# A change to a kernel

A Trainium2 kernel in raw Bass. Each change is traced through the code before it is run; then its result is given, and at the end why.

## The inputs

From the reference program:

~~~python
D_MODEL = 1024
BATCH = 1
SEQ = 1024
DEPTH = 2
DEC_BATCH = 8
DEC_SEQ = 4
PAST_LEN = 2048
PAGE_SIZE = 128
N_EVEN = (DEPTH + 1) // 2
N_ODD = DEPTH // 2
W_CONV = D_MODEL // 2
CONV_WIDTH = 31
N_HEADS = 8
HEAD_DIM = 64
KV_HEADS = 2
GROUP = N_HEADS // KV_HEADS
W_ATTN = N_HEADS * HEAD_DIM
KV_W = 2 * KV_HEADS * HEAD_DIM
CMP_STRIDE = 16
CMP_BLOCK = 2 * CMP_STRIDE
SEL_BLOCK = 64
N_SEL = 16
WINDOW = 512
Q_BLOCK = 128
W_POOL = D_MODEL
POOL_WINDOWS = (2, 4, 8, 16)
N_POOL_GROUPS = 4
POOL_GROUP_W = W_POOL // N_POOL_GROUPS
POOL_MAX = 16
LN_EPS = 1e-5
NEG_INF = -1e30
SEL_FORCE = 1e9
DEEPNORM_ALPHA = (2 * DEPTH) ** 0.25
DEEPNORM_BETA = (8 * DEPTH) ** -0.25
EVEN_SPLITS = (W_CONV, W_CONV, W_CONV, W_ATTN, KV_W, KV_W, KV_W, 3 * N_HEADS, W_ATTN)
E_IN = 3 * W_CONV + 2 * W_ATTN + 3 * KV_W + 3 * N_HEADS
kernel_name = 'hybrid_conv_nsa_pool_decoder_step'
~~~

The reference program's inputs, by name, type and shape:

~~~text
x_prompt: float32 [1, 1024, 1024]
x_sample: float32 [8, 4, 1024]
cache_kv_cmp: float32 [1, 160, 128, 2, 2, 64]
cache_kv_sel: float32 [1, 160, 128, 2, 2, 64]
state_win_kv: float32 [1, 8, 512, 2, 2, 64]
state_conv: float32 [1, 8, 30, 512]
state_pool: float32 [1, 8, 15, 1024]
page_table: int32 [8, 16]
w_in_even: float32 [1, 1024, 3352]
w_cmp: float32 [1, 32, 2, 2, 64]
conv_w: float32 [1, 31, 512]
conv_b: float32 [1, 512]
conv_ln_g: float32 [1, 512]
conv_ln_b: float32 [1, 512]
w_out_even: float32 [1, 1024, 1024]
w_in_odd: float32 [1, 1024, 2048]
w_pool_grp: float32 [1, 4, 256, 256]
pool_scale: float32 [1, 1024]
w_out_odd: float32 [1, 1024, 1024]
ln_g: float32 [2, 1024]
ln_b: float32 [2, 1024]
~~~

## The kernel

This version passes the check below. Parts that the changes do not touch are left out, as marked.

~~~python
from contextlib import ExitStack
import numpy as np
import concourse.bass as bass
from concourse import mybir
F32 = mybir.dt.float32
F32R = mybir.dt.float32r
BF16 = mybir.dt.bfloat16
I32 = mybir.dt.int32
ALU = mybir.AluOpType
ACT = mybir.ActivationFunctionType
AX = mybir.AxisListType.X
P = 128
D = 1024
SEQ = 1024
DB, DS = 8, 4
NSAMP = DB * DS
T = SEQ + NSAMP
CH = T // 3
KT = D // P
# ... lines 20 to 24 left out
PAST, PAGE = 2048, 128
# ... lines 26 to 30 left out
NBLK = PAST // SELB
NFREE = NBLK - 2
NPICK = 16 - 3
WIN = 512
# ... lines 35 to 43 left out
VW = PMAX - 1 + SEQ
VS = PMAX - 1 + DS
# ... lines 46 to 56 left out
def program(nc, x_prompt, x_sample, cache_kv_cmp, cache_kv_sel, state_win_kv, state_conv, state_pool, page_table,
# ... lines 58 to 61 left out
    with ctx:
# ... lines 63 to 72 left out
        PS = ctx.enter_context(nc.psum_tensor("PS", [P, 8, 512], F32))
# ... lines 74 to 76 left out
        Q = at("Q", [P, 4, T], F32, 67584)
# ... lines 78 to 113 left out
        STAT = const("STAT", [P, 48])
# ... lines 115 to 117 left out
        CWT = SM[:, 0:136].rearrange("p (i k) -> p i k", i=4)
# ... lines 119 to 151 left out
        TM = at("TM", [P, NTT, 768], F32, 164832)
        def values_copied(eng):
            eng.wait_ge(s_tma, 3)
            eng.wait_ge(s_tmv, 2)
# ... lines 156 to 184 left out
        def sp_program(sp):
# ... lines 186 to 219 left out
            for t in range(DS):
                sp.dma_start(gate_dram[:, :, t, :], GTOK[t:NSAMP:DS, 8, :].rearrange("p (g c) -> p g c", c=3)).then_inc(s_gd, 16)
            sp.wait_ge(s_gd, 16 * DS)
            for a in range(2):
                sp.dma_start(GR[:, a, :], gate_dram[4 * a:4 * a + 4].rearrange("b g t c -> (b g t) c")).then_inc(s_gr, 16)
# ... lines 225 to 241 left out
        def low(eng, m):
            n = width(m)
            eng.wait_ge(s_wh, m + 1)
            eng.tensor_tensor(WL[:, m % 2, :, 0:n], WRAW[:, m % 2, :, 0:n], WH[:, m % 2, :, 0:n].bitcast(F32),
                              ALU.subtract).then_inc(s_wl, 1)
        def pool_program(po):
            k = [0]
            def link(ins):
                k[0] += 1
                ins.then_inc(s_pool, 1)
                po.wait_ge(s_pool, k[0])
# ... lines 253 to 262 left out
            def gather(n):
# ... lines 264 to 291 left out
            for i in range(4):
                po.wait_ge(s_ys, i + 1)
                po.tensor_tensor(Y[:, i, :], Y[:, i, :], AG[i][:, :], ALU.mult).then_inc(s_ya, 1)
# ... lines 295 to 299 left out
        def act_program(act):
# ... lines 301 to 363 left out
            def deviation(c):
                act.wait_ge(s_sqr, 4 * c + 4)
                act.activation(RSTD[:, c, :], PS[:, LN_BANK[1][c], 0:CH], ACT.Sqrt, bias=EPSC[:, :]).then_inc(s_stdc, 1)
# ... lines 367 to 380 left out
            for m in range(NM + 1):
# ... lines 382 to 384 left out
                if m in (3, 4, 6, 8):
                    i = (3, 4, 6, 8).index(m)
                    act.wait_ge(s_u, i + 1)
                    act.activation(Y[:, i, 0:SEQ], U[:, i, 0:SEQ], ACT.Identity, bias=CWT[:, i, CW:CW + 1],
                                   scale=CWT[:, i, 0:1]).then_inc(s_tap0, 1)
# ... lines 390 to 395 left out
                elif m == 20:
                    act.wait_ge(s_ut, 1)
                    act.activation(UROW[0:CW - 1, 0, :], PS[0:CW - 1, 6, :], ACT.Copy).then_inc(s_ue, 1)
                    act.activation(UROW[:, 1, :], PS[0:NSAMP, 7, :], ACT.Copy).then_inc(s_ue, 1)
# ... lines 400 to 402 left out
                elif m == 23:
                    act.wait_ge(s_gt, 1)
                    act.activation(GTOK[:, 0:8, :], PS[:, 7, 0:192].rearrange("p (t g) -> p t g", g=24), ACT.Copy)
                    act.activation(GTOK[0:NSAMP, 8, :], PS[0:NSAMP, 7, 192:216], ACT.Copy).then_inc(s_gtok, 1)
# ... lines 407 to 425 left out
            act.activation(TM[0:NSAMP, 8, 384:768], PS[0:NSAMP, 7, 0:384], ACT.Copy).then_inc(s_tma, 1)
            act_late(act)
        def dve_program(v):
            k = [0]
            def link(ins):
                k[0] += 1
                ins.then_inc(s_dve, 1)
                v.wait_ge(s_dve, k[0])
# ... lines 434 to 479 left out
            def compress_prompt():
                v.wait_ge(s_ev, 2 + M_KV + 2)
                for x in range(2):
# ... lines 483 to 489 left out
                    v.tensor_tensor(KCT[:, x, 0:NCP], AB[:, 0:NCP], AB[:, 65:128], ALU.add).then_inc(s_kct, 1)
# ... lines 491 to 509 left out
            TAPS = [(pair, t, i) for pair in range(2) for t in range(1, CW) for i in (2 * pair, 2 * pair + 1)]
            done = [0]
            def taps(n):
                for c in range(done[0], min(done[0] + n, len(TAPS))):
                    pair, t, i = TAPS[c]
# ... lines 515 to 519 left out
                    v.scalar_tensor_tensor(dst, src, CWT[:, i, t:t + 1], dst, ALU.mult, ALU.add).then_inc(s_cv, 1)
# ... lines 521 to 550 left out
            for c in range(3):
# ... lines 552 to 554 left out
                for i in range(4):
                    v.tensor_tensor(Y[:, i, cols], Y[:, i, cols], RSTD[:, c, :], ALU.mult).then_inc(s_yn, 1)
# ... lines 557 to 560 left out
        def pe_program(pe):
# ... lines 562 to 703 left out
            for n in range(5):
                if n == 4:
                    pe.wait_ge(s_stdc, 3)
                    for j, x in enumerate((3, 4, 5)):
                        ins = pe.transpose(PS[0:NSAMP, 7, j * P:j * P + P], KV[:, x, SEQ:T], ident[:, :])
# ... lines 709 to 717 left out
        (s_sc, s_nm, s_exp, s_rc, s_scl, s_tpt, s_pted, s_ptea, s_pv, s_om, s_oh, s_ol) = sems(
            "s_sc", "s_nm", "s_exp", "s_rc", "s_scl", "s_tpt", "s_pted", "s_ptea", "s_pv", "s_om", "s_oh", "s_ol")
# ... lines 720 to 725 left out
        NMX, DEN, RCP = (STAT[:, 12 * i:12 * i + 12] for i in range(3))
        CMPB, SELBR, WINB = 0, 1, 2
        UNITS = [(qt, gp, br) for qt in range(SEQ // P) for gp in range(2) for br in (SELBR, WINB, CMPB)]
        NP = 2 * len(UNITS)
        NO = 2 * (SEQ // P)
        QBD = at("QBD", [P, DB, 32], F32, 122496)
        SE = at("SE", [P, 64], F32, 124320)
        GR = STAT[:, 36:42].rearrange("p (a c) -> p a c", a=2)
        TCOL = SE[:, 6:7]
        C4 = SE[:, 7:11]
# ... lines 736 to 741 stand in the diff
        LOW = at("LOW", [P, 8], F32, 125376)
        GSM = at("GSM", [P, P], F32, 192480)
        LT = at("LT", [P, NFREE, NFREE], F32, 114048)
        RG = at("RG", [P, NFREE, NFREE], F32, 192480)
        RE = at("RE", [P, NFREE, NFREE], F32, 196096)
        RING = at("RING", [P, 2, 4096], F32, 126720)
        KTS = at("KTS", [P, 2, 512], F32, 114048)
        SS = at("SS", [P, PAST + NSAMP], F32, 192480)
        SW = at("SW", [P, WIN + NSAMP], F32, 200800)
# ... lines 751 to 753 left out
        M32, CNT, SCR = (TM[:, 2 * i:2 * i + 2, 256:288] for i in range(3))
        def window(b):
            return TM[:, 4 * (b % 2):4 * (b % 2) + 4, 0:256]
        (s_qbd, s_gr, s_wc0, s_wc1, s_cnm, s_cex, s_pcn, s_pcg, s_rank, s_snm, s_eex, s_ern, s_esc, s_pvb, s_lt,
         s_gsm2, s_xf, s_xe) = sems(
            "s_qbd", "s_gr", "s_wc0", "s_wc1", "s_cnm", "s_cex", "s_pcn", "s_pcg", "s_rank", "s_snm", "s_eex",
            "s_ern", "s_esc", "s_pvb", "s_lt", "s_gsm2", "s_xf", "s_xe")
        s_wc = [s_wc0, s_wc1]
        s_ring = sems("s_ring0", "s_ring1")
        def key_tiles(u):
            qt, _, br = UNITS[u]
            return {SELBR: list(range(qt + 1)), WINB: list(range(max(0, qt - 4), qt + 1)), CMPB: [0]}[br]
        def nkeys(u):
            return NCP if UNITS[u][2] == CMPB else P * len(key_tiles(u))
        def banks_each(u):
            return -(-nkeys(u) // 512)
        def probs(u, x, k0, n):
            return {SELBR: PRS, WINB: PRW, CMPB: PRC}[UNITS[u][2]][:, x, k0:k0 + n]
        def mask_of(u):
            qt, _, br = UNITS[u]
            n = nkeys(u)
            if br == CMPB:
                return mask_cmp[:, 56 - 8 * qt:56 - 8 * qt + NCP]
# ... lines 777 to 864 stand in the diff
            n = banks_each(j // 4)
            nxt = (nxt + n - 1) // n * n % NB
            row_waits.append(max(holder.get(nxt + i, -1) for i in range(n)))
            row_bank.append(nxt)
# ... lines 869 to 894 stand in the diff
                    v, rows = {SELBR: (TM[:, kt, 384 + hb:384 + hb + HD], P), WINB: (TM[:, kt, 640 + hb:640 + hb + HD], P),
                               CMPB: (VC[0:NCP, hb:hb + HD], NCP)}[br]
# ... lines 897 to 906 stand in the diff
            def sample(x):
                if x[0] == "csc":
                    pe.wait_ge(s_qbd, 1)
                    pe.wait_ge(s_kcts, 1)
                    for b in range(DB):
                        ins = pe.matmul(PS[rows_of(b), 7, b // 4 * P:b // 4 * P + NCS], QBD[:, b, :], KCTS[:, b, 0:NCS],
                                        start=True, stop=True)
                    ins.then_inc(s_xf, 1)
                elif x[0] == "gs":
# ... lines 916 to 921 left out
                elif x[0] == "pct":
# ... lines 923 to 927 left out
                elif x[0] == "kt":
                    _, b, i = x
# ... lines 930 to 949 left out
                elif x[0] == "pt":
                    _, gi, i = x
                    r = grp_rows(gi)
                    bank7_free(x)
                    pe.wait_ge(s_esc, 2 * gi + (2 if i == 2 else 1))
                    if i < 2:
                        for c in range(8):
                            ins = pe.transpose(PS[:, 7, 64 * c:64 * c + 64], SS[r, (8 * i + c) * P:(8 * i + c + 1) * P], ident[r, r])
                    else:
                        for c in range(4):
                            pe.transpose(PS[:, 7, 64 * c:64 * c + 64], SW[r, c * P:c * P + P], ident[r, r])
                        pe.transpose(PS[0:NSAMP, 7, 256:320], SS[r, PAST:PAST + NSAMP], ident[r, r])
                        ins = pe.transpose(PS[0:NSAMP, 7, 320:384], SW[r, WIN:WIN + NSAMP], ident[r, r])
                    ins.then_inc(s_xf, 1)
                elif x[0] == "pv":
                    _, gi, part = x
                    if part == 0:
                        bank7_free(("pv", gi, PV_PARTS - 1))
                    terms = []
                    for n in range(23):
                        for b in (2 * gi, 2 * gi + 1):
# ... lines 971 to 975 left out
                            elif n < 22:
                                v0 = 384 + 256 * (n - 20)
                                p, w = PTN[:, n - 20, c0:c0 + 32], TM[0:NSAMP, 8, v0:v0 + P]
                            else:
                                p, w = PTC[0:NCS, b // 4, rows_of(b)], VCN[0:NCS, b, :]
                            terms.append((n, b, p, w))
                    for n, b, p, w in terms[12 * part:12 * part + 12]:
                        ins = pe.matmul(PS[rows_of(b), 7, 0:P], p, w, start=(n == 0), stop=(n == 22))
                    if part == PV_PARTS - 1:
                        ins.then_inc(s_pvb, 1)
                elif x[0] == "ot":
# ... lines 987 to 994 stand in the diff
                    u = p // 2
                    qt, gp, br = UNITS[u]
                    g = 2 * gp + p % 2
                    k0, nk = P * key_tiles(u)[0], nkeys(u)
                    for b in range(0, nk, 512):
                        w = min(512, nk - b)
                        for h in range(2):
                            hb, j = HD * h, 2 * p + h
                            if b == 0 and row_waits[j] >= 0:
                                pe.wait_ge(s_exp, row_waits[j] + 1)
                            keys = {SELBR: KV[hb:hb + HD, 2, :], WINB: KV[hb:hb + HD, 4, :], CMPB: KCT[hb:hb + HD, 0, :]}[br]
                            ins = pe.matmul(PS[:, row_bank[j] + b // 512, 0:w], Q[hb:hb + HD, g, tok(qt)],
# ... lines 1007 to 1015 stand in the diff
                        pe.wait_ge(*evac_count(t - 2))
                    for h in range(2):
                        for gl in range(2):
# ... lines 1019 to 1031 stand in the diff
            rows = NCP if UNITS[u][2] == CMPB else P
# ... lines 1033 to 1047 stand in the diff
                    for a in range(2):
# ... lines 1049 to 1060 stand in the diff
                    if x[0] == "pct":
                        ins = copy(PTC[:, :, :], PS[:, 7, 0:2 * P].rearrange("p (a r) -> p a r", a=2))
                    elif x[0] == "kt":
                        act.wait_ge(s_rank, 2)
                        ins = copy(KTS[:, x[1] % 2, :], PS[:, 7, :])
                    elif x[2] < 2:
                        ins = copy(PTS[:, 8 * x[2]:8 * x[2] + 8, :], PS[:, 7, :].rearrange("p (j r) -> p j r", j=8))
                    else:
# ... lines 1069 to 1080 stand in the diff
            def recip(p):
                c = stat(p, 0)
                d = DEN[:, c:c + 2]
                v.wait_ge(s_exp, 2 * p + 2)
                if UNITS[p // 2][2] == CMPB:
                    link(v.tensor_scalar(d, d, 1e-30, None, ALU.max))
                v.reciprocal(RCP[:, c:c + 2], d).then_inc(s_rc, 1)
            def lowest(out, in0, mask, acc):
                return v.tensor_tensor_reduce(out=out, in0=in0, in1=mask, scale=-SCALE, scalar=1e27, op0=ALU.add, op1=ALU.min,
                                              accum_out=acc)
            def sample(x):
                if x[0] == "cmax":
                    v.wait_ge(s_xf, filled[("csc",)])
                    v.memset(PC[:, :, NCS:P], 0.0)
                    for a in range(2):
                        ins = v.tensor_reduce(EMX[:, a:a + 1], PS[:, 7, a * P:a * P + NCS], AX, ALU.max)
                    link(ins)
                    v.tensor_scalar(ENM[:, 0:2], EMX[:, 0:2], -SCALE, None, ALU.mult).then_inc(s_cnm, 1)
                elif x[0] == "cnorm":
                    for a in range(2):
                        v.wait_ge(s_cex, a + 1)
                        link(v.reciprocal(ERC[:, a:a + 1], EDN[:, a:a + 1]))
                        v.tensor_scalar(PC[:, a, 0:NCS], PC[:, a, 0:NCS], ERC[:, a:a + 1], None, ALU.mult).then_inc(s_pcn, 1)
                elif x == ("take", ("gs",)):
                    v.wait_ge(s_gr, 32)
                    link(v.memset(M32[:, :, :], 0.0))
                    v.wait_ge(s_xf, filled[("gs",)])
                    for a in range(2):
                        ins = v.tensor_reduce(SCR[:, a, :], PS[:, 7, a * P:a * P + P].rearrange("p (k e) -> p k e", e=4)[:, :, 0:3],
                                              AX, ALU.add)
                    ins.then_inc(s_xe, 1)
                    for a in range(2):
                        v.tensor_scalar(PC[:, a, :], PC[:, a, :], GR[:, a, 0:1], None, ALU.mult).then_inc(s_pcg, 1)
                    v.wait_ge(s_pcg, 2)
                elif x[0] == "rank":
                    _, a, n = x
                    me = SCR[:, a, 1:1 + NFREE].unsqueeze(2).to_broadcast([P, NFREE, NFREE])
                    other = SCR[:, a, 1:1 + NFREE].unsqueeze(1).to_broadcast([P, NFREE, NFREE])
# ... lines 1119 to 1130 stand in the diff
                        v.wait_ge(s_rank, a + 1)
                elif x[0] == "low":
                    gi = x[1]
                    r = grp_rows(gi)
                    v.wait_ge(*emptied(("new", gi)))
                    v.tensor_reduce(ENM[r, 2:3], LOW[r, 0:5], AX, ALU.min)
# ... lines 1137 to 1143 stand in the diff
                    gi = x[1]
                    r, a = grp_rows(gi), gi // 2
                    if x[0] == "pv":
                        v.wait_ge(s_pvb, gi + 1)
                        v.tensor_copy(OS[r, a, :], PS[r, 7, 0:P]).then_inc(s_xe, 1)
                        return
                    v.wait_ge(s_xf, filled[x] - len([y for y in BANK7[:filled[x]] if y[0] == "pv"]))
                    if x[0] == "sc" and x[2] < 4:
                        i = x[2]
                        lowest(SS[r, i * 512:i * 512 + 512].rearrange("p (j n) -> p j n", j=4),
                               PS[r, 7, :].rearrange("p (j n) -> p j n", j=4),
                               M128[r, a, :].unsqueeze(1).to_broadcast([64, 4, P]), LOW[r, i:i + 1]).then_inc(s_xe, 1)
                    elif x[0] == "sc":
                        oldest = PS[r, 7, :].rearrange("p (k n) -> p k n", k=4)[:, :, 0]
                        link(v.tensor_tensor(oldest, oldest, WM4[r, :], ALU.add))
                        lowest(SW[r, 0:WIN], PS[r, 7, :], MASKC[r, 0:WIN], LOW[r, 5:6]).then_inc(s_xe, 1)
                    elif x[0] == "new":
                        lowest(SS[r, PAST:], PS[r, 7, 0:NSAMP], NEWM[r, a, :], LOW[r, 4:5])
                        lowest(SW[r, WIN:], PS[r, 7, NSAMP:2 * NSAMP], NEWM[r, a, :], LOW[r, 6:7]).then_inc(s_xe, 1)
                    else:
                        a = x[1]
                        for h in range(2):
                            hb = HD * h
                            o = BG[hb:hb + HD, :, SEQ + 16 * a:SEQ + 16 * a + 16].rearrange("p g (b t) -> p b g t", t=DS)
                            src = PS[hb:hb + HD, 7, 0:P].rearrange("p (b h g t) -> p b h g t", b=4, h=2, g=GROUP)[:, :, h]
# ... lines 1169 to 1188 stand in the diff
                        .then_inc(s_om, 1)
                elif ev[0] == "H":
# ... lines 1191 to 1196 stand in the diff
                    sample(ev)
            v.wait_ge(s_om, NO)
            v.wait_ge(*emptied(BANK7[-1]))
            v.sem_inc(s_done_attn, 1)
        (s_masks,) = sems("s_masks")
        def pool_masks(po, link):
            po.wait_ge(s_urow, 16 * (1 + DB))
            link(po.memset(MASKC[:, :], 0.0))
            link(po.affine_select(out=MASKC[:, SEQ - P:SEQ], in_=MASKC[:, SEQ - P:SEQ], compare_op=ALU.is_ge, fill=NEG, base=0,
                                  pattern=[[-1, P]], channel_multiplier=1))
            link(po.memset(MASKW[:, :], 0.0))
            link(po.affine_select(out=MASKW[:, 0:P], in_=MASKW[:, 0:P], compare_op=ALU.is_ge, fill=NEG, base=-1,
                                  pattern=[[1, P]], channel_multiplier=-1))
            link(po.affine_select(out=MASKW[:, WIN:WIN + P], in_=MASKW[:, WIN:WIN + P], compare_op=ALU.is_ge, fill=NEG, base=0,
# ... lines 1211 to 1214 left out
            for g in range(GROUP):
                link(po.affine_select(out=GSM[:, :].rearrange("p (a g t) -> p a g t", g=GROUP, t=DS),
                                      in_=GSM[:, :].rearrange("p (a g t) -> p a g t", g=GROUP, t=DS),
                                      compare_op=ALU.not_equal, fill=1.0, base=-DS * g,
                                      pattern=[[-16, 8], [0, GROUP], [-1, DS]], channel_multiplier=1))
            po.sem_inc(s_gsm2, 1)
        def pool_attention(po, link):
            def gather(b):
                po.indirect_dma_start(out=RING[:, b % 2, :], out_offset=None, in_=sel_chunks,
# ... lines 1224 to 1230 stand in the diff
                    u = p // 2
                    qt, gp, br = UNITS[u]
                    po.wait_ge(s_rc, p + 1)
                    for h in range(2):
                        c = (GROUP * h + 2 * gp + p % 2) * 3 + br
                        x = probs(u, 2 * (p % 2) + h, 0, nkeys(u))
# ... lines 1237 to 1250 stand in the diff
                    if ev[1]:
                        po.wait_ge(s_pvb, ev[1])
                    else:
                        po.wait_ge(s_al, 4)
                    for b in (2 * ev[1], 2 * ev[1] + 1):
                        gather(b)
# ... lines 1257 to 1261 left out
        def dve_queries(v, link):
            v.wait_ge(s_tmt, 5)
            link(v.memset(QBD[:, :, :], 0.0))
            for h in range(2):
                hb = HD * h
                ins = v.tensor_copy(QBD[hb:hb + HD, :, 16 * h:16 * h + 16].rearrange("p b (g t) -> p b g t", g=GROUP),
                                    Q[hb:hb + HD, :, SEQ:T].rearrange("p g (b t) -> p b g t", t=DS))
            ins.then_inc(s_qbd, 1)
        def dve_prep(v, link):
# ... lines 1271 to 1274 left out
            v.tensor_scalar(WM4, C4, TCOL, NEG, ALU.is_le, ALU.mult)
            link(v.tensor_scalar(NM4, C4, TCOL, NEG, ALU.is_gt, ALU.mult))
            new = NEWM[:, :, :].rearrange("p a (b t) -> p (a b) t", t=DS)
            link(v.tensor_tensor(new, new, NM4.unsqueeze(1).to_broadcast([P, 2 * DB, DS]), ALU.add))
        (s_iota,) = sems("s_iota")
        def pool_prep(po, link):
# ... lines 1281 to 1283 left out
            new = NEWM[:, :, :].rearrange("p a (b t) -> p a b t", t=DS)
# ... lines 1285 to 1290 left out
            po.affine_select(out=LT[:, :, :], in_=LT[:, :, :], compare_op=ALU.is_ge, fill=0.0, base=-1,
                             pattern=[[1, NFREE], [-1, NFREE]], channel_multiplier=0).then_inc(s_lt, 1)
        def act_join(act):
            act.wait_ge(s_sc, 2 * NP)
# ... lines 1295 to 1300 left out
        def dve_join(v):
            def low(tt):
# ... lines 1303 to 1315 left out
        R = [at("R0", [P, 3, D], F32, 134144), at("R1", [P, 3, D], F32, 139520)]
# ... lines 1317 to 1320 left out
        OUT = dict(zip(names, sems(*[f"s_o_{n}" for n in names])))
        LEFT = dict(wor0=48, wor1=48, wor2=48, wor3=48, woh=KT, wol=KT // 2, gb=32, xr0=16 * 5, xr1=16 * 4, y=NTT, res=NTT, var=NTT, std=NTT,
                    aff=NTT, xt=0, xh=0, xl=0, st0=48, st1=48, st2=48)
        def wait_out(eng, layer, name, value):
            eng.wait_ge(OUT[name], value + (LEFT[name] if layer else 0))
        def wait_wol(eng, layer, kk):
            if layer:
                wait_out(eng, 1, "wol", kk + 1)
            else:
                eng.wait_ge(OUT[("wol", "wod")[kk % 2]], kk // 2 + 1)
# ... lines 1331 to 1366 left out
        def sp_out_tiles(sp, layer):
            s = OUT
            for tt in range(NTT):
# ... lines 1370 to 1374 left out
                sp.dma_start(RES_OUT[layer](tt), R[layer][0:n, tt % 3, :]).then_inc(s[f"st{tt % 3}"], 16)
# ... lines 1376 to 1448 left out
        def dve_out(v, link, layer):
            s = OUT
            def low(tt):
# ... lines 1452 to 1457 left out
            for tt in range(NTT):
# ... lines 1459 to 1474 left out
                v.tensor_scalar(st[:, 14:15], st[:, 13:14], EPS, None, ALU.add).then_inc(s["var"], 1)
# ... lines 1476 to 1480 left out
                v.scalar_tensor_tensor(r, r, st[:, 15:16], GB[0:n, 1, :], ALU.mult, ALU.add).then_inc(s["aff"], 1)
            if layer == 0:
                v.memset(V[:, :, 0:PMAX - 1], 0.0).then_inc(s_hist, 1)
# ... lines 1484 to 1504 left out
        V = at("V", [P, KT, VW + DB * VS], F32, 67584)
# ... lines 1506 to 1552 left out
        def pe_mixer(pe):
# ... lines 1554 to 1570 left out
            def two(pair):
                for slot in range(2):
                    pe.wait_ge(s_wl2, pair * 2 + (slot + 1))
                    pe.wait_ge(s_ev2, pair * 2 + (slot + 1))
# ... lines 1575 to 1610 left out
        def act_mixer(act):
# ... lines 1612 to 1619 left out
            for m in range(NM2):
# ... lines 1621 to 1641 left out
                if m == VLAST_AFTER + 2:
# ... lines 1643 to 1646 left out
                    for ct in range(2):
                        act.activation(D0H[:, ct, 0:SEQ], V[:, ct, PMAX - 1:VW], ACT.Copy)
                        act.activation(D0H[:, ct, SEQ:T].rearrange("p (b t) -> p b t", b=DB),
                                       samples(V[:, ct, VW:])[:, :, PMAX - 1:VS], ACT.Copy).then_inc(s_d0h, 1)
            for ct in range(2, KT):
                act.wait_ge(s_d, ct + 1)
                act.activation(XH[:, ct, 0:SEQ], V[:, ct, PMAX - 1:VW], ACT.Copy)
                act.activation(XH[:, ct, SEQ:T].rearrange("p (b t) -> p b t", b=DB),
                               samples(V[:, ct, VW:])[:, :, PMAX - 1:VS], ACT.Copy).then_inc(s_dh, 1)
# ... lines 1656 to 1672 left out
        def dve_mixer(v, link):
# ... lines 1674 to 1687 left out
            for ct in range(KT):
# ... lines 1689 to 1692 left out
                v.tensor_copy(VLAST[:, ct, 15:47].rearrange("p (b t) -> p b t", b=DB),
                              samples(V[:, ct, VW:])[:, :, PMAX - 1:VS]).then_inc(s_vl, 1)
# ... lines 1695 to 1710 left out
            v.tensor_copy(VROW[:, 1, :], flat(PS[0:NSAMP, 6:8, :])).then_inc(s_ve, 1)
            for ct in range(2):
                v.wait_ge(s_d0h, ct + 1)
                v.tensor_tensor(D0L[:, ct, 0:SEQ], V[:, ct, PMAX - 1:VW], D0H[:, ct, 0:SEQ].bitcast(F32), ALU.subtract)
                v.tensor_tensor(D0L[:, ct, SEQ:T].rearrange("p (b t) -> p b t", b=DB),
                                samples(V[:, ct, VW:])[:, :, PMAX - 1:VS],
                                D0H[:, ct, SEQ:T].bitcast(F32).rearrange("p (b t) -> p b t", b=DB), ALU.subtract).then_inc(s_d0l, 1)
            v.wait_ge(s_mm2, NM2)
            v.sem_inc(s_d, KT)
            for ct in range(2, KT):
                v.wait_ge(s_dh, ct - 1)
                v.tensor_tensor(XL[:, ct, 0:SEQ], V[:, ct, PMAX - 1:VW], XHf[:, ct, 0:SEQ], ALU.subtract)
                v.tensor_tensor(XL[:, ct, SEQ:T].rearrange("p (b t) -> p b t", b=DB),
                                samples(V[:, ct, VW:])[:, :, PMAX - 1:VS],
                                XHf[:, ct, SEQ:T].rearrange("p (b t) -> p b t", b=DB), ALU.subtract).then_inc(s_dl, 1)
            for ct in range(KT + 2):
                if ct < KT:
                    v.wait_ge(s_gm, ct + 1)
                    gt = GT[:, ct, :].rearrange("p (a c) -> p a c", a=3)
                    v.scalar_tensor_tensor(gt, PS[:, 3 * (ct % 2):3 * (ct % 2) + 3, 0:CH], PSC[:, ct:ct + 1], gt, ALU.mult,
                                           ALU.mult).then_inc(s_ge, 1)
# ... lines 1732 to 1747 left out
            pool_out_weights(po, 0)
            pool_mixer_weights(po)
            pool_out_weights(po, 1)
        def act_late(act):
            act_attention(act)
            act_join(act)
# ... lines 1754 to 1760 stand in the diff
            dve_mixer(v, link)
            dve_out(v, link, 1)
        def pe_late(pe):
            pe_attention(pe)
            pe.wait_ge(s_done_attn, 1)
            pe_out(pe, 0)
# ... lines 1767 to 1770 left out
        def _(sp):
            sp_program(sp)
        @block.gpsimd
        def _(po):
            pool_program(po)
        @block.scalar
        def _(act):
            act_program(act)
        @block.vector
        def _(v):
            dve_program(v)
        @block.tensor
        def _(pe):
# ... lines 1784 to 1790 left out
def kernel(**inputs):
# ... lines 1792 to 1795 left out
    for name in _INS:
        a = np.ascontiguousarray(inputs[name])
        arrays["in_" + name] = a
        args.append(nc.dram_tensor("in_" + name, a.shape, mybir.dt.from_np(a.dtype), kind="ExternalInput").ap())
    for i, shape in enumerate(_OUTS):
        args.append(nc.dram_tensor(f"out_{i}", shape, F32, kind="ExternalOutput").ap())
# ... lines 1802 to 1804 left out
~~~

## The check

Each version is built for the chip and then run in the instruction-level simulator with its race detector on. The run must end, and the outputs must be finite and agree with the reference within bounds. A version can fail by a data race, a semaphore race, a deadlock, NaN or inf, wrong values, a read of memory that it has not written, or a refusal by the build. The simulator fills memory that was never written with NaN and refuses most reads of bytes that still belong to an earlier tile.

## Change 1, to the kernel above

~~~diff
--- before.py
+++ after.py
@@ -736,6 +736,7 @@
         NM4 = SE[:, 11:15]
         WM4 = SE[:, 15:19]
         EMX, ENM, EDN, ERC = (SE[:, 27 + 4 * i:31 + 4 * i] for i in range(4))
+        EDN2 = SE[:, 44:45]
         TI = at("TI", [P, 8], I32, 124320 + 256)
         NEWM = at("NEWM", [P, 2, NSAMP], F32, 124608)
         PTN = at("PTN", [NSAMP, 2, 64], F32, 124864)
@@ -777,88 +778,6 @@
             if br == WINB and qt >= 4:
                 return MASKW[:, :]
             return MASKC[:, SEQ - n:SEQ]
-        PV_PARTS = 4
-        SAMPLE = [(("csc",), 6000, 1600), (("cmax",), 0, 0), (("cexp",), 0, 0), (("cnorm",), 0, 0),
-                   (("gs",), 4000, 600), (("take", ("gs",)), 0, 0), (("pct",), 1500, 300), (("take", ("pct",)), 0, 0)]
-        SAMPLE += [(("rank", a, n), 2000, 0) for a in range(2) for n in range(3)]
-        for gi in range(4):
-            for i in range(5):
-                for b in (2 * gi, 2 * gi + 1):
-                    first = i == 0 and b == 2 * gi
-                    SAMPLE += [(("kt", b, i), (16000 if gi else 2000) if first else 1000, 600), (("take", ("kt", b, i)), 0, 0)]
-                SAMPLE += [(("sc", gi, i), 1000, 700), (("take", ("sc", gi, i)), 0, 0)]
-            SAMPLE += [(("new", gi), 1000, 500), (("take", ("new", gi)), 0, 0),
-                       (("low", gi), 0, 0), (("sexp", gi), 500, 0), (("srec", gi), 2500, 0), (("sscale", gi), 0, 0)]
-            for i in range(3):
-                SAMPLE += [(("pt", gi, i), 1000 if i else 2500, 700), (("take", ("pt", gi, i)), 0, 0)]
-            SAMPLE += [(("pv", gi, k), 100 if k else 1000, 1600) for k in range(PV_PARTS)]
-            if gi < 3:
-                SAMPLE.append((("gather", gi + 1), 0, 0))
-            SAMPLE.append((("take", ("pv", gi, PV_PARTS - 1)), 0, 0))
-            if gi % 2:
-                SAMPLE += [(("ot", gi // 2), 1000, 300), (("take", ("ot", gi // 2)), 0, 0)]
-        BANK7 = [x[1] for x, _, _ in SAMPLE if x[0] == "take"]
-        BANK7.insert(0, ("csc",))
-        filled = {x: n + 1 for n, x in enumerate(BANK7)}
-        def emptied(x):
-            if x == ("csc",):
-                return s_cex, 2
-            return s_xe, filled[x] - (filled[x] > filled[("csc",)])
-        ORDER = []
-        turn_unit, unit_last_turn, scores_end = [], {}, {}
-        todo = [(u, i) for u in range(len(UNITS)) for i in range(len(key_tiles(u)))]
-        at_ns, pair, since, later, to_exp, to_rcp, scaled = 0, 0, 0, [], [], [], -1
-        nxt_sample, sample_at = 0, SAMPLE[0][1]
-        LAG = 5000
-        FIRST_H = 4
-        while pair < NP or todo or nxt_sample < len(SAMPLE):
-            if pair == NP and not todo:
-                at_ns = max(at_ns, sample_at)
-            while nxt_sample < len(SAMPLE) and sample_at <= at_ns:
-                x, _, cost = SAMPLE[nxt_sample]
-                ORDER.append(x)
-                at_ns += cost
-                nxt_sample += 1
-                if nxt_sample < len(SAMPLE):
-                    sample_at = at_ns + SAMPLE[nxt_sample][1]
-            if pair == NP and not todo:
-                ORDER += later
-                later = []
-                continue
-            u, i = todo[0] if todo else (len(UNITS), 0)
-            slot_free = pair < NP and (pair // 2 < 3 or pair // 2 - 3 < u)
-            ready = todo and scaled >= 2 * u + 1 and (at_ns - scores_end[u] >= LAG or not slot_free)
-            exp_now, rcp_now, to_rcp, to_exp = to_exp, to_rcp, to_exp, []
-            if ready and (since < 2 or not slot_free):
-                ORDER.append(("T", len(turn_unit), u, i))
-                turn_unit.append(u)
-                unit_last_turn[u] = len(turn_unit) - 1
-                todo.pop(0)
-                at_ns += 1050
-                since += 1
-                turned_branch = UNITS[u][2] == CMPB
-            else:
-                ORDER.append(("S", pair))
-                at_ns += nkeys(pair // 2) * 2 + 150
-                if pair % 2:
-                    scores_end[pair // 2] = at_ns
-                to_exp = [pair]
-                pair += 1
-                since = 0
-                turned_branch = False
-            ORDER += [("E", p) for p in exp_now] + [("C", p) for p in rcp_now]
-            scaled = max([scaled] + rcp_now)
-            if pair == NP and to_exp:
-                ORDER += [("C", p) for p in to_rcp] + [("E", NP - 1), ("C", NP - 1)]
-                scaled, to_exp, to_rcp = NP - 1, [], []
-            ORDER += later
-            later = [("O", u // 3)] if turned_branch else []
-            if pair == NP and not todo:
-                ORDER.append(("F",))
-        ORDER += later
-        for n, x in enumerate([("H", i) for i in range(4)] + [("gather", 0), ("prep",)]):
-            ORDER.insert(FIRST_H + 2 * n, x)
-        ORDER.insert(FIRST_H + 40, ("prep2",))
         NB = 4
         row_bank, row_waits, holder, nxt = [], [], {}, 0
         for j in range(2 * NP):
@@ -869,26 +788,131 @@
             for i in range(n):
                 holder[nxt + i] = j
             nxt = (nxt + n) % NB
+        TURNS = [(u, i) for u in range(len(UNITS)) for i in range(len(key_tiles(u)))]
+        unit_last_turn = {u: t for t, (u, i) in enumerate(TURNS)}
+        PV_PARTS = 4
+        todo = {e: {} for e in ("PE", "DVE", "ACT", "POOL")}
+        def step(engine, kind, what, ns, *after):
+            todo[engine].setdefault(kind, []).append((what, ns, [x for x in after if x]))
+        for p in range(NP):
+            u, n = p // 2, nkeys(p // 2)
+            step("PE", "S", ("S", p), 100 + 3.44 * n, *{("E", w // 2, w % 2) for w in row_waits[2 * p:2 * p + 2] if w >= 0})
+            for h in range(2):
+                step("DVE", "M", ("M", p, h), 180 + 1.13 * n, ("S", p))
+                step("ACT", "E", ("E", p, h), 250 + 0.84 * n, ("M", p, h), ("T", unit_last_turn[u - 3]) if u >= 3 else None)
+            step("DVE", "R", ("R", p), 170 if UNITS[u][2] != CMPB else 450, ("E", p, 1))
+            step("POOL", "C", ("C", p), 660 + 1.7 * n, ("R", p))
+        for t, (u, i) in enumerate(TURNS):
+            step("PE", "T", ("T", t), 520, ("C", 2 * u), ("C", 2 * u + 1), ("P", t - 2) if t >= 2 else None)
+            step("PE", "V", ("V", t), 550, ("P", t), ("O", u // 3 - 1) if u % 3 == 0 and i == 0 and u else None)
+        for n in range(NO):
+            step("DVE", "O", ("O", n), 420, ("V", unit_last_turn[3 * n + 2]))
+        step("DVE", "Q", ("queries",), 1800)
+        for i in range(4):
+            step("DVE", "H", ("H", i), 1250)
+        BANK7 = []
+        bank7 = [None]
+        def fill(x, ns, *after):
+            step("PE", "X", x, ns, bank7[0], *after)
+            if x[0] != "pv" or x[2] == PV_PARTS - 1:
+                BANK7.append(x)
+        def take(engine, x, ns, *after):
+            step(engine, "X", ("take", x), ns, x, *after)
+            bank7[0] = ("take", x)
+        fill(("csc",), 1200, ("queries",))
+        step("DVE", "X", ("cmax",), 800, ("csc",))
+        step("ACT", "X", ("cexp",), 750, ("cmax",))
+        bank7[0] = ("cexp",)
+        step("DVE", "X", ("cnorm",), 800, ("cexp",))
+        fill(("gs",), 800, ("cnorm",))
+        take("DVE", ("gs",), 1400)
+        fill(("pct",), 400, ("take", ("gs",)))
+        take("ACT", ("pct",), 450)
+        step("POOL", "X", ("gather", 0), 2000, ("H", 3))
+        step("POOL", "X", ("prep",), 3300)
+        step("DVE", "X", ("prep2",), 1000, ("prep",))
+        for a in range(2):
+            for n in range(6):
+                step("DVE", "X", ("rank", a, n), 1050 if n < 4 else 800, ("prep",))
+        for gi in range(4):
+            for i in range(5):
+                for b in (2 * gi, 2 * gi + 1):
+                    fill(("kt", b, i), 520, ("gather", gi))
+                    take("ACT", ("kt", b, i), 600, ("rank", 1, 5))
+                fill(("sc", gi, i), 1000)
+                take("DVE", ("sc", gi, i), 770 if i < 4 else 920)
+            fill(("new", gi), 350)
+            take("DVE", ("new", gi), 550)
+            step("DVE", "X", ("low", gi), 330)
+            for k in range(3):
+                step("ACT", "X", ("sexp", gi, k), 1100 if k < 2 else 920, ("low", gi))
+            step("DVE", "X", ("srec", gi), 400, ("sexp", gi, 2))
+            for k in range(2):
+                step("POOL", "X", ("sscale", gi, k), 810 if k else 2080, ("srec", gi))
+            for i in range(3):
+                fill(("pt", gi, i), 550, ("sscale", gi, i // 2))
+                take("ACT", ("pt", gi, i), 600)
+            for k in range(PV_PARTS):
+                fill(("pv", gi, k), 1350 if k < PV_PARTS - 1 else 1000)
+                bank7[0] = None
+            take("DVE", ("pv", gi, PV_PARTS - 1), 250)
+            if gi < 3:
+                step("POOL", "X", ("gather", gi + 1), 2000, ("pv", gi, PV_PARTS - 1))
+            if gi % 2:
+                fill(("ot", gi // 2), 200)
+                take("DVE", ("ot", gi // 2), 450)
+        URGENT = {"PE": "XSVT", "DVE": "PRMOQXH", "ACT": "PEX", "POOL": "CX"}
+        HANDOVER = 130
+        order = {e: [] for e in todo}
+        now, end, copies, copier = dict.fromkeys(todo, 0), {}, {"DVE": [], "ACT": []}, []
+        while any(todo[e][k] for e in todo for k in todo[e]) or copies["DVE"] or copies["ACT"]:
+            first = None
+            for e in todo:
+                for rank, kind in enumerate(URGENT[e]):
+                    if kind == "P":
+                        if not copies[e]:
+                            continue
+                        t = copies[e][0]
+                        what, ns, after = ("P", t), 690 if e == "DVE" else 600, [("T", t)] + ([("V", t - 2)] if t >= 2 else [])
+                    elif todo[e].get(kind):
+                        what, ns, after = todo[e][kind][0]
+                    else:
+                        continue
+                    if all(x in end for x in after):
+                        begin = max([now[e]] + [end[x] + (13000 if x[0] == "gather" else HANDOVER) for x in after])
+                        if first is None or (begin, rank if e == first[2] else -1) < first[:2]:
+                            first = (begin, rank, e, kind, what, ns)
+            begin, _, e, kind, what, ns = first
+            now[e] = end[what] = begin + ns
+            order[e].append(what)
+            (copies[e] if kind == "P" else todo[e][kind]).pop(0)
+            if kind == "T":
+                free = {c: max(now[c], end[what]) + ns * (1 + len(copies[c])) for c, ns in (("DVE", 690), ("ACT", 600))}
+                copier.append(min(("ACT", "DVE"), key=free.get))
+                copies[copier[-1]].append(what[1])
+        filled = {x: n + 1 for n, x in enumerate(BANK7)}
+        def emptied(x):
+            if x == ("csc",):
+                return s_cex, 2
+            return s_xe, filled[x] - (filled[x] > filled[("csc",)])
         def scores_of(p, h):
             u, b0 = p // 2, row_bank[2 * p + h]
             return flat(PS[:, b0:b0 + banks_each(u), :])[:, 0:nkeys(u)]
         def stat(p, h):
             return 2 * (p % 6) + h
         def evac_count(t):
-            return (s_pted, t // 2 + 1) if t % 2 == 0 else (s_ptea, t // 2 + 1)
+            return s_pted if copier[t] == "DVE" else s_ptea, copier[:t + 1].count(copier[t])
         def rows_of(b):
             return slice(32 * (b % 4), 32 * (b % 4) + 32)
         def grp_rows(gi):
             return slice(64 * (gi % 2), 64 * (gi % 2) + 64)
         def pe_attention(pe):
-            pending = [None]
             def values(t, u, i):
                 qt, gp, br = UNITS[u]
                 pe.wait_ge(*evac_count(t))
                 first = br == SELBR and i == 0
-                n = 2 * qt + gp
-                if first and n:
-                    pe.wait_ge(s_om, n)
+                if first and u:
+                    pe.wait_ge(s_om, u // 3)
                 kt = key_tiles(u)[i]
                 for h in range(2):
                     hb = HD * h
@@ -897,10 +921,6 @@
                     ins = pe.matmul(PS[hb:hb + HD, 6, 256 * gp:256 * gp + 256], v, PT[0:rows, t % 2, 256 * h:256 * h + 256],
                                     start=first, stop=(br == CMPB))
                 ins.then_inc(s_pv, 1)
-            def flush():
-                if pending[0]:
-                    values(*pending[0])
-                pending[0] = None
             def bank7_free(x):
                 if filled[x] > 1:
                     pe.wait_ge(*emptied(BANK7[filled[x] - 2]))
@@ -987,8 +1007,9 @@
                     bank7_free(x)
                     pe.transpose(PS[:, 7, 0:P], OS[:, x[1], :], ident[:, :]).then_inc(s_xf, 1)
             pe.wait_ge(s_ev, 2 + NM + 1)
-            for ev in ORDER:
-                if ev == ("S", 1):
+            values_from = next(p for p in range(NP) if max(row_bank[2 * p:2 * p + 2]) + banks_each(p // 2) > 3)
+            for ev in order["PE"]:
+                if ev == ("S", values_from):
                     values_copied(pe)
                 if ev[0] == "S":
                     p = ev[1]
@@ -1007,9 +1028,9 @@
                                             keys[:, k0 + b:k0 + b + w], start=True, stop=True)
                             if b + w == nk:
                                 ins.then_inc(s_sc, 1)
-                    flush()
                 elif ev[0] == "T":
-                    _, t, u, i = ev
+                    t = ev[1]
+                    u, i = TURNS[t]
                     pe.wait_ge(s_scl, 4 * u + 4)
                     cols = NCP if UNITS[u][2] == CMPB else P
                     if t >= 2:
@@ -1019,13 +1040,12 @@
                             c = 256 * h + P * gl
                             ins = pe.transpose(PS[0:cols, 4 + t % 2, c:c + P], probs(u, 2 * gl + h, i * P, cols), ident[:, :])
                     ins.then_inc(s_tpt, 1)
-                    flush()
-                    pending[0] = (t, u, i)
-                elif ev[0] == "F":
-                    flush()
+                elif ev[0] == "V":
+                    values(ev[1], *TURNS[ev[1]])
                 else:
                     sample(ev)
-        def evacuate_turn(eng, copy, t, u, sem):
+        def evacuate_turn(eng, copy, t, sem):
+            u = TURNS[t][0]
             eng.wait_ge(s_tpt, t + 1)
             if t >= 2:
                 eng.wait_ge(s_pv, t - 1)
@@ -1033,15 +1053,13 @@
             copy(PT[0:rows, t % 2, :], PS[0:rows, 4 + t % 2, :]).then_inc(sem, 1)
         def act_attention(act):
             copy = lambda o, i: act.activation(o, i, ACT.Copy)
-            def exponential(p):
-                u = p // 2
-                if u >= 3:
+            def exponential(p, h):
+                u, c = p // 2, stat(p, h)
+                if u >= 3 and h == 0:
                     act.wait_ge(s_tpt, unit_last_turn[u - 3] + 1)
-                for h in range(2):
-                    c = stat(p, h)
-                    act.wait_ge(s_nm, 2 * p + h + 1)
-                    act.activation(probs(u, 2 * (p % 2) + h, 0, nkeys(u)), scores_of(p, h), ACT.Exp, bias=NMX[:, c:c + 1],
-                                   scale=-1.0, accum_out=DEN[:, c:c + 1]).then_inc(s_exp, 1)
+                act.wait_ge(s_nm, 2 * p + h + 1)
+                act.activation(probs(u, 2 * (p % 2) + h, 0, nkeys(u)), scores_of(p, h), ACT.Exp, bias=NMX[:, c:c + 1],
+                               scale=-1.0, accum_out=DEN[:, c:c + 1]).then_inc(s_exp, 1)
             def sample(x):
                 if x[0] == "cexp":
                     act.wait_ge(s_cnm, 1)
@@ -1049,12 +1067,12 @@
                         act.activation(PC[:, a, 0:NCS], PS[:, 7, a * P:a * P + NCS], ACT.Exp, bias=ENM[:, a:a + 1], scale=SCALE,
                                        accum_out=EDN[:, a:a + 1]).then_inc(s_cex, 1)
                 elif x[0] == "sexp":
-                    gi = x[1]
+                    _, gi, k = x
                     r = grp_rows(gi)
                     act.wait_ge(s_snm, gi + 1)
-                    for i, t in enumerate((SS, SW)):
-                        act.activation(t[r, :], t[r, :], ACT.Exp, bias=ENM[r, 2 + i:3 + i], scale=-1.0,
-                                       accum_out=EDN[r, 2 + i:3 + i]).then_inc(s_eex, 1)
+                    half = (PAST + NSAMP) // 2
+                    t, i, total = ((SS[r, 0:half], 2, EDN[r, 2:3]), (SS[r, half:], 2, EDN2[r, :]), (SW[r, :], 3, EDN[r, 3:4]))[k]
+                    act.activation(t, t, ACT.Exp, bias=ENM[r, i:i + 1], scale=-1.0, accum_out=total).then_inc(s_eex, 1)
                 elif x[0] == "take" and x[1][0] in ("pct", "kt", "pt"):
                     x = x[1]
                     act.wait_ge(s_xf, filled[x] - len([y for y in BANK7[:filled[x]] if y[0] == "pv"]))
@@ -1069,12 +1087,11 @@
                         copy(PTW[:, :, :], PS[:, 7, 0:256].rearrange("p (j r) -> p j r", j=4))
                         ins = copy(PTN[:, :, :], PS[0:NSAMP, 7, 256:384].rearrange("p (j r) -> p j r", j=2))
                     ins.then_inc(s_xe, 1)
-            for ev in ORDER:
+            for ev in order["ACT"]:
                 if ev[0] == "E":
-                    exponential(ev[1])
-                elif ev[0] == "T":
-                    if ev[1] % 2:
-                        evacuate_turn(act, copy, ev[1], ev[2], s_ptea)
+                    exponential(*ev[1:])
+                elif ev[0] == "P":
+                    evacuate_turn(act, copy, ev[1], s_ptea)
                 else:
                     sample(ev)
         def dve_attention(v, link):
@@ -1119,12 +1136,15 @@
                     if n == 0:
                         v.wait_ge(s_lt, 1)
                         link(v.tensor_tensor(RE[:, :, :], other, me, ALU.is_equal))
+                    elif n == 1:
                         link(v.tensor_tensor(RE[:, :, :], RE[:, :, :], LT[:, :, :], ALU.mult))
-                    elif n == 1:
+                    elif n == 2:
                         link(v.tensor_tensor(RG[:, :, :], other, me, ALU.is_gt))
+                    elif n == 3:
                         link(v.tensor_tensor(RG[:, :, :], RG[:, :, :], RE[:, :, :], ALU.add))
+                    elif n == 4:
+                        link(v.tensor_reduce(CNT[:, a, 0:NFREE], RG[:, :, :], AX, ALU.add))
                     else:
-                        link(v.tensor_reduce(CNT[:, a, 0:NFREE], RG[:, :, :], AX, ALU.add))
                         link(v.tensor_scalar(M32[:, a, 1:1 + NFREE], CNT[:, a, 0:NFREE], NPICK - 0.5, NEG, ALU.is_gt, ALU.mult))
                         v.tensor_copy(M128[:, a, :].rearrange("p (k e) -> p k e", e=4),
                                       M32[:, a, :].unsqueeze(2).to_broadcast([P, NBLK, 4])).then_inc(s_rank, 1)
@@ -1137,7 +1157,8 @@
                     v.tensor_reduce(ENM[r, 3:4], LOW[r, 5:7], AX, ALU.min).then_inc(s_snm, 1)
                 elif x[0] == "srec":
                     r = grp_rows(x[1])
-                    v.wait_ge(s_eex, 2 * x[1] + 2)
+                    v.wait_ge(s_eex, 3 * x[1] + 3)
+                    link(v.tensor_tensor(EDN[r, 2:3], EDN[r, 2:3], EDN2[r, :], ALU.add))
                     v.reciprocal(ERC[r, 2:4], EDN[r, 2:4]).then_inc(s_ern, 1)
                 elif x[0] == "take" and x[1][0] in ("sc", "new", "pv", "ot"):
                     x = x[1]
@@ -1169,20 +1190,17 @@
                             ins = v.tensor_tensor(o, src, o, ALU.mult)
                         ins.then_inc(s_xe, 1)
             v.wait_ge(s_masks, 1)
-            for ev in ORDER:
-                if ev[0] == "S":
-                    p = ev[1]
-                    c = stat(p, 0)
-                    for h in range(2):
-                        v.wait_ge(s_sc, 2 * p + h + 1)
-                        lowest(scores_of(p, h), scores_of(p, h), mask_of(p // 2), NMX[:, c + h:c + h + 1]).then_inc(s_nm, 1)
-                elif ev[0] == "C":
+            for ev in order["DVE"]:
+                if ev[0] == "M":
+                    _, p, h = ev
+                    v.wait_ge(s_sc, 2 * p + h + 1)
+                    lowest(scores_of(p, h), scores_of(p, h), mask_of(p // 2), NMX[:, stat(p, h):stat(p, h) + 1]).then_inc(s_nm, 1)
+                elif ev[0] == "R":
                     recip(ev[1])
-                elif ev[0] == "T":
-                    if ev[1] % 2 == 0:
-                        evacuate_turn(v, v.tensor_copy, ev[1], ev[2], s_pted)
+                elif ev[0] == "P":
+                    evacuate_turn(v, v.tensor_copy, ev[1], s_pted)
                 elif ev[0] == "O":
-                    qt, gp = ev[1] // 2, ev[1] % 2
+                    qt, gp, _ = UNITS[3 * ev[1]]
                     o = BG[:, 2 * gp:2 * gp + 2, tok(qt)]
                     v.wait_ge(s_pv, unit_last_turn[3 * ev[1] + 2] + 1)
                     v.tensor_tensor(o, PS[:, 6, 256 * gp:256 * gp + 256].rearrange("p (g t) -> p g t", g=2), o, ALU.mult)\
@@ -1191,6 +1209,8 @@
                     i = ev[1]
                     v.wait_ge(s_ah, i + 1)
                     v.tensor_tensor(XL[:, i, :], Y[:, i, :], XHf[:, i, :], ALU.subtract).then_inc(s_al, 1)
+                elif ev[0] == "queries":
+                    dve_queries(v, link)
                 elif ev[0] == "prep2":
                     dve_prep(v, link)
                 else:
@@ -1224,7 +1244,7 @@
                                       in_offset=bass.IndirectOffsetOnAxis(ap=idx[:, 40 + b:41 + b], axis=0))\
                     .then_inc(s_ring[b % 2], 16)
             scaled_pairs = 0
-            for ev in ORDER:
+            for ev in order["POOL"]:
                 if ev[0] == "C":
                     scaled_pairs += 1
                     p = ev[1]
@@ -1237,14 +1257,14 @@
                         po.tensor_scalar(x, x, RCP[:, stat(p, h):stat(p, h) + 1], GTOK[:, qt, c:c + 1], ALU.mult, ALU.mult)\
                             .then_inc(s_scl, 1)
                 elif ev[0] == "sscale":
-                    gi = ev[1]
+                    _, gi, i = ev
                     r, a = grp_rows(gi), gi // 2
+                    x = (SS, SW)[i]
                     po.wait_ge(s_ern, gi + 1)
                     po.wait_ge(s_scl, 2 * scaled_pairs)
-                    for i, x in enumerate((SS, SW)):
-                        po.tensor_scalar(x[r, :], x[r, :], ERC[r, 2 + i:3 + i], GR[r, a, 1 + i:2 + i], ALU.mult, ALU.mult)\
-                            .then_inc(s_esc, 1)
-                    po.wait_ge(s_esc, 2 * gi + 2)
+                    po.tensor_scalar(x[r, :], x[r, :], ERC[r, 2 + i:3 + i], GR[r, a, 1 + i:2 + i], ALU.mult, ALU.mult)\
+                        .then_inc(s_esc, 1)
+                    po.wait_ge(s_esc, 2 * gi + i + 1)
                 elif ev[0] == "prep":
                     pool_prep(po, link)
                 elif ev[0] == "gather":
@@ -1754,7 +1774,6 @@
             act_mixer(act)
             act_out(act, 1)
         def dve_late(v, link):
-            dve_queries(v, link)
             dve_attention(v, link)
             dve_join(v)
             dve_out(v, link, 0)
~~~

### Trace

**Step 1. Hunks in diff order.**
- `EDN2 = SE[:, 44:45]`: a new fp32 column.
- `SAMPLE`/`ORDER` go. `TURNS`, `todo`, `step`, `fill`/`take`, a list scheduler, `order[e]` and `copier` replace them.
- `evac_count` uses `copier` (s_pted, s_ptea; banks 4 and 5, PT).
- `values` waits `s_om >= u // 3` (bank 6). `flush` goes and V becomes an event.
- `values_from` replaces `("S", 1)`.
- `exponential` is split by h, and `sexp` into 3 parts (s_eex).
- `rank` goes from 3 to 6 parts per a. `srec` adds EDN2 and waits `3*gi+3`.
- The DVE loop has M, R, P, O and queries. `sscale` is split in 2 (s_esc).
- `dve_queries` moves from `dve_late` into the DVE list.

**Step 2. EDN2 bytes.** SE is `[P, 64]` at 124320 and ends at 124576, where TI starts. EMX is 27:31, ENM 31:35, EDN 35:39, ERC 39:43. Column 44 is inside SE and outside all of these. Its writer is `sexp` k=1 through accum_out. Its reader is `srec`, after `s_eex >= 3*gi+3`: 3, 6, 9, 12 against three ACT increments per group. Lines 751 to 753 are left out; no printed name uses column 44.

**Step 3. sexp halves.** `half = 2080 // 2 = 1040`; `0:1040` and `1040:2080` cover SS, and k=2 covers SW. All use bias `ENM[r, i]`. The sum `EDN + EDN2` is under `link`, so the reciprocal waits for it, as the Trainium skill's VectorE page demands for a same-engine read after write. Both inputs start at partition 0 or 64 together, so no quadrants differ. Can group gi+2 overwrite EDN2 early? Its sexp waits `s_snm gi+3`, incremented by DVE long after `srec gi`, which bank-7 traffic through sscale and pt separates.

**Step 4. Copies on a varying engine.** T is popped first in first out, so `copier[t]` belongs to turn t, and each `copies[e]` is a queue in t order. `copier[:t + 1].count(copier[t])` is therefore the exact increment number of copy t on its engine's semaphore. Can copy t+2 on the other engine overwrite PT slot t%2 early? `eng.wait_ge(s_pv, t - 1)` for t+2 reads `s_pv >= t+1`, so V(t) has finished, and V(t) waited for copy t. T(t+2) waits `evac_count(t)` before bank 4+t%2. For t=0 and 1 there is nothing earlier to wait for inside attention. The last turn is the same.

**Step 5. Bank 6.** UNITS go qt, gp, br, so a SELBR unit has u = 3(2qt+gp) and `u // 3` is the old n: 0, 1, ... 15. O(n) waits the last turn of unit 3n+2. A start flag clears bits for the whole bank in its quadrants, but all earlier O's are finished by then. O takes qt, gp from `UNITS[3*n]`, the same values.

**Step 6. Score rows and statistics.** E(p,h) keeps p-then-h order, so `s_exp` still counts 2p+h+1. The `s_tpt` wait stands only at h=0, and h=1 follows in the ACT list. Could NMX, DEN or RCP slot p%6 be reused too soon? M(p) needs S(p), whose `row_waits` require exponentials of at most a few rows back in four banks. E(p+6) waits the last T of unit u, which waited `s_scl 4u+4`, hence C(p) and R(p). That chain protects DEN and RCP.

**Step 7. First trips, bank 7.** Row banks are 0, 1 for p=0 and 2, 3 for p=1 (128 keys, one bank each). `3 + 1 > 3` gives `values_from = 1`. Can `csc` precede S(1) and write bank 7 while TM copies read it? Queries start at 0 and end at 1800, so csc begins at 1930 or later. S(0) occupies 0 to 540 and S(1) begins at 540. S(1) is first, with `values_copied` before it. V(0) also comes later, since it needs C(1).

**Step 8. Can the lists deadlock?** Each engine's list is a sequence from one common topological order, so the modelled edges must cover the waits. S: s_exp rows, modelled. M: S. E: M and T of u-3. R: E(p,1). C: R. T: both C's and P(t-2). V: P(t) and O. gather 0: `s_al 4`, modelled by H 3. gather gi: pv gi-1. kt take: `s_rank 2`, modelled by rank(1,5). pt i: `s_esc 2gi+1` for i=0,1 and `2gi+2` for i=2, matching `i // 2`. rank's `s_lt` is modelled by prep. `s_ah`, `s_gr`, `s_kcts` and `s_tmt` come from outside. ACT's attention loop never handled H.

**Step 9. Does the builder loop end?** The X queue heads run csc, cmax, cexp, cnorm, gs and so on. POOL's head is gather 0 after H 3, then prep; DVE's prep2 and the ranks follow. No head waits on an entry behind itself. `bank7[0] = None` between pv parts only removes an edge that PE order supplies.

**Step 10. Bank 7 counts.** BANK7 starts with csc (1), gs (2), pct (3). `emptied(gs)` is `s_xe 1`, `emptied(csc)` is `s_cex 2`. Only the last pv part enters the list, as before. Increments of s_xe by ACT and DVE stay serial, because each fill waits for the preceding take.

**Step 11. rank and sscale.** n=0..5 carry the old six operations; every producer is linked and n=5 keeps its `s_rank` wait. RG (192480) overlays GSM, but rank follows `take gs`, which waited for the gs matmul. Pool's first sscale ends with `s_esc 2gi+1`, the second with `2gi+2`. pt 0 and 1 read only SS.

**Step 12. Queries moved.** `dve_queries` now runs after `s_masks`; pool_masks shows no wait on s_qbd. PE csc still waits `s_qbd 1`. `link` is the same counter. The name resolves at call time, after its def.

**Step 13. Earlier csc and cmax.** They may now run before the H events. PC, KCTS and Y have left-out addresses, so an overlay cannot be checked. SE and QBD lie below RING's 126720, and QBD was already written before H.

**Step 14. Weighing.** No fault follows from printed lines. The riskiest new access is a PT slot written by either engine, closed by `eng.wait_ge(s_pv, t - 1)` with the counts of `evac_count`. What remains is the unseen addresses and producers around the earlier csc. The forecast is a pass.

Verdict before the run: it passes the check (chance of passing: 82 in 100).

### Result

The version passed the check. It also gave the right result on a Trainium2 chip.

## Why change 1 passed

A near version failed with a data race:

~~~text
PsumBankConflict: PSUM bank conflict (core 0): PE WRITE(PS) and the earlier DVE READ(PS) both use PSUM bank 6, partitions 0-31, and nothing orders them: the earlier instruction is DVE instruction #433 and engine PE is only synchronized with DVE instructions through #432.
Prior Instruction I-3424 : DVE TensorTensor wait:S[s_pv]>=3 out=[dt.float32@BG_52_set:[[4224, 128], [1056, 2], [1, 128]]] in=[dt.float32@PS_set+3072:[[4096, 128], [1, 256]], dt.float32@BG_52_set:[[4224, 128], [1056, 2], [1, 128]]] op=AluOpType.mult  update:S[s_om]++1
[cut]
~~~

From that version to this one:

~~~diff
--- before.py
+++ after.py
@@ -805,5 +805,5 @@
         for t, (u, i) in enumerate(TURNS):
             step("PE", "T", ("T", t), 520, ("C", 2 * u), ("C", 2 * u + 1), ("P", t - 2) if t >= 2 else None)
-            step("PE", "V", ("V", t), 550, ("P", t), ("O", u // 3 - 2) if u % 3 == 0 and i == 0 and u >= 6 else None)
+            step("PE", "V", ("V", t), 550, ("P", t), ("O", u // 3 - 1) if u % 3 == 0 and i == 0 and u else None)
         for n in range(NO):
             step("DVE", "O", ("O", n), 420, ("V", unit_last_turn[3 * n + 2]))
@@ -912,6 +912,6 @@
                 pe.wait_ge(*evac_count(t))
                 first = br == SELBR and i == 0
-                if first and u >= 6:
-                    pe.wait_ge(s_om, u // 3 - 1)
+                if first and u:
+                    pe.wait_ge(s_om, u // 3)
                 kt = key_tiles(u)[i]
                 for h in range(2):
~~~

The tightest place is PSUM bank 6. Both `gp` halves share it, at columns 0-255 and 256-511. With V now a list event of its own, a new unit's first value matmul may come up while DVE still reads the preceding half in `("O", n)`. The guard is `if first and u:` with `pe.wait_ge(s_om, u // 3)`. The units come in threes per half, so this waits for every earlier O: 1 at `u` = 3, 2 at `u` = 6. It equals the old wait on `n = 2 * qt + gp`. `("O", u // 3 - 1)` puts the same edge into the scheduler.

The near version waited only from `u >= 6`, for `u // 3 - 1`. At `u` = 3 PE had no wait on O(0). The message shows this: the DVE read waits `s_pv` >= 3, which is O(0) after turns 0, 1 and 2. It reads 256 columns at `PS_set+3072`, and 6 x 512 = 3072. PE writes columns 256-511 there, so the columns are disjoint but the bank is the same.

The rule comes from the message and from the Trainium skill's PSUM page: two engines in one bank and quadrant must be ordered, whatever columns they touch. That page records colliding reads as mostly wrong on trn2; the near version on a chip is not run.

The trace in hindsight. Step 5 decided it: it showed that `u // 3` equals the old `n` and that all earlier O's are finished before a unit starts, which is what the near version lacked.

Step 11 is false in "carry the old six operations": the old three parts held seven, namely is_equal, mult, is_gt, add, reduce, tensor_scalar and tensor_copy. The last two share n=5, so its conclusion stands.

Step 2 (other SE columns), step 8 (producer of `s_kcts`), step 12 (part of `pool_masks`) and step 13 (addresses of PC, KCTS and Y) rested on left-out lines. The pass shows no fault there on the simulated run, and the chip gave the right result.

To carry over. When a schedule lets value matmuls run as separate events, check that the first write to a shared PSUM bank waits for the latest read of that bank by another engine, even when the two use different column halves.
